# A change to a kernel

A Trainium2 kernel in Tile for eight cores. Each change is traced through the code before it is run; then its result is given, and at the end why.

## The inputs

From the reference program:

~~~python
D_MODEL = 1024
BATCH = 1
SEQ = 1024
DEPTH = 2
CHUNK = 64
N_MIXERS = 2
N_S5 = (DEPTH + 1) // 2
N_GLA = DEPTH // 2
S5_GROUP = 16
S5_GROUPS = D_MODEL // S5_GROUP
S5_STATE = 64
DT_MIN = 1e-3
DT_MAX = 1e-1
GLA_HEADS = 4
GLA_QK = D_MODEL // 2
GLA_DK = GLA_QK // GLA_HEADS
GLA_DV = D_MODEL // GLA_HEADS
GLA_GATE_RANK = 16
GLA_GATE_TAU = 16.0
GLA_IN = 2 * GLA_QK + D_MODEL + GLA_GATE_RANK + D_MODEL
D_FF = 4 * D_MODEL
EPS = 1e-6
kernel_name = "chunk_causal_s5_gla_hybrid"
~~~

The reference program's inputs, by name, type and shape, before any split over the cores:

~~~text
x: bfloat16 [1, 1024, 1024]
c: bfloat16 [1, 1024]
w_ada: bfloat16 [2, 1024, 6144]
b_ada: bfloat16 [2, 6144]
norm_mix: bfloat16 [2, 1024]
norm_mlp: bfloat16 [2, 1024]
s5_a_re: bfloat16 [1, 64, 64]
s5_a_im: bfloat16 [1, 64, 64]
s5_log_dt: bfloat16 [1, 64]
s5_b_re: bfloat16 [1, 64, 64, 16]
s5_b_im: bfloat16 [1, 64, 64, 16]
s5_c_re: bfloat16 [1, 64, 16, 64]
s5_c_im: bfloat16 [1, 64, 16, 64]
s5_d: bfloat16 [1, 1024]
s5_w_glu: bfloat16 [1, 1024, 2048]
gla_w_in: bfloat16 [1, 1024, 3088]
gla_w_gate2: bfloat16 [1, 16, 512]
gla_b_gate: bfloat16 [1, 512]
gla_g_norm: bfloat16 [1, 1024]
gla_w_out: bfloat16 [1, 1024, 1024]
w_ff1: bfloat16 [2, 1024, 4096]
w_ff2: bfloat16 [2, 4096, 1024]
norm_final: bfloat16 [1024]
~~~

## The kernel

This version passes the check below. Parts that the changes do not touch are left out, as marked.

~~~python
import math
from contextlib import ExitStack
import numpy as np
import concourse.bass as bass
import concourse.tile as tile
from concourse import mybir
from concourse.libnrt import PhysicalAddress
from concourse.replica_groups import get_dma_mask_from_physical, logical_to_physical_core_id
from concourse.kernels.custom_comms.mesh import tile_mesh_allgather_device, tile_mesh_alltoall_device
_R8 = ("core_a", "core_b", "hbm")
ALL = [list(range(8))]
BF = mybir.dt.bfloat16
F32 = mybir.dt.float32
ACT = mybir.ActivationFunctionType
OP = mybir.AluOpType
# ... lines 16 to 30 left out
def _route(arm, a, b):
    base = arm.logical - arm.logical % 8
    pa = logical_to_physical_core_id(base + a, arm.node_id_4)
    pb = logical_to_physical_core_id(base + b, arm.node_id_4)
    return PhysicalAddress.from_phys(pb, node_id=arm.node_id_4), get_dma_mask_from_physical(pa, pb)
def _const_tables():
# ... lines 37 to 52 left out
    cst = np.concatenate(
        [ident, rep, maskg, np.tile(pw, (128, 1)), np.tile(cidx, (128, 1)), mc, ms], axis=1
    ).astype(np.float32)
    seg = np.zeros((128, 128), np.float32)
    for j in range(8):
        for r in range(j + 1, 8):
            for c in range(16):
                seg[j * 16 + c, r * 16 + c] = 1.0
    seg = np.concatenate([seg, seg.T], axis=1).astype(np.float32)
    pm = np.zeros((8, 8), np.float32)
    for p in range(8):
        pm[p, p] = 1.0
    return cst, pm, seg
def kernel(tc: tile.TileContext, ins: dict, outs: list) -> None:
    nc = tc.nc
    cst_np, pm_np, seg_np = _const_tables()
    CW = cst_np.shape[1]
    cst_d = nc.inline_tensor(cst_np, name="cst_table")
    seg_d = nc.inline_tensor(seg_np, name="seg_table")
    pm_d = nc.inline_tensor(pm_np, name="pm_table")
    out = outs[0]
    with (
        tc.sbuf_pool(name="wp", bufs=1) as wp,
        tc.sbuf_pool(name="sb", bufs=1) as sb,
# ... lines 77 to 82 stand in the diff
            return wp.tile([128, 4096], BF, name="wchunk", tag="W", bufs=12)
        def PA(name="pa"):
# ... lines 85 to 91 stand in the diff
            keep = name in KEEP or (name[:2] in ("A_", "rv", "ss", "rs") and name not in ("rsx", "ssx", "rsx1", "sst"))
            return (sb if keep else phase[0]).tile(shape, dt, name=name, tag=tag or name, bufs=bufs)
        x = ins["x"]
        xv = x.rearrange("b (c s) d -> c (b s) d", s=8)
        cst = T([128, CW], F32, "cst")
# ... lines 97 to 103 left out
        xtb = T([128, 1024], BF, "xtb")
        pmb = T([128, 8], F32, "pmb")
        bre = ins["s5_b_re"][0].rearrange("g p h -> p g h")
        bim = ins["s5_b_im"][0].rearrange("g p h -> p g h")
        def dup(a):
            return a.unsqueeze(1).broadcast_to([8, 2, 64])
        nc.scalar.dma_start(arow[:, 0], dup(ins["s5_a_re"][0]))
        nc.sync.dma_start(prow1[0:8, :], ins["c"].rearrange("a (k p) -> (a k) p", p=128))
        nc.scalar.dma_start(arow[:, 1], dup(ins["s5_a_im"][0]))
        nc.sync.dma_start(prow1[8:9, :], ins["s5_d"][0:1, :])
        nc.scalar.dma_start(dtb[:], ins["s5_log_dt"][0:1, :].broadcast_to([128, 8]))
        nc.sync.dma_start(cst[:], cst_d[:, :])
        nc.scalar.dma_start(Craw[:, 0, :], ins["s5_c_re"][0].rearrange("g h p -> (g h) p"))
        nc.sync.dma_start(BB[0:64, 0], bre)
        nc.scalar.dma_start(Craw[:, 1, :], ins["s5_c_im"][0].rearrange("g h p -> (g h) p"))
# ... lines 119 to 121 left out
        nc.sync.dma_start(xtb[:], x[0, bass.ds(pid * 128, 128), :])
        ident32 = cst[:, 0:128]
        rep32 = cst[:, 128:256]
        maskg = cst[:, 256:264]
        pw = cst[:, 264:280]
        cidx = cst[:, 280:408]
        maskc = cst[:, 408:424]
        masks = cst[:, 424:432]
        big_dmas = []
        def sync_dep(d, on, why):
            tc.add_manual_dep(
                d.ins, on.ins.name,
# ... lines 134 to 136 left out
        def big_dma(dst, src, hold=None):
            half = dst.shape[1] // 2
            for sl in (slice(0, half), slice(half, 2 * half)):
                d = nc.sync.dma_start(dst[:, sl], src[:, sl])
                if hold is not None:
                    sync_dep(d, hold, "a message goes first")
                    hold = None
                if len(big_dmas) >= 3:
# ... lines 145 to 161 stand in the diff
            big_dma(
                t[:].rearrange("p (ko c) -> p ko c", ko=8),
                w2d[:, c0 : c0 + 512].rearrange("(ko p) c -> p ko c", p=128),
                hold,
            )
            return t[:].rearrange("p (ko c) -> p ko c", ko=8)
        def load_rows(w2d, r0):
            t = W()
            big_dma(
                t[:].rearrange("p (ko c) -> p ko c", ko=4),
                w2d[r0 : r0 + 512, :].rearrange("(ko p) c -> p ko c", p=128),
            )
            return t[:].rearrange("p (ko c) -> p ko c", ko=4)
        nfb = T([128, 1024], BF, "nfb")
# ... lines 176 to 188 stand in the diff
        nc.vector.memset(halfpi[:], math.pi / 2)
        half = T([128, 1], F32, "half")
        nc.vector.memset(half[:], 0.5)
        E = T([128, 8, 15, 16], BF, "E")
        zc = T([128, 8, 129], BF, "zc")
        zs = T([128, 8, 129], BF, "zs")
        nc.vector.memset(E[:, :, 8:15, :], 0.0)
        nc.vector.memset(zc[:, :, 0:1], 0.0)
        nc.vector.memset(zs[:, :, 0:1], 0.0)
        nc.gpsimd.dma_start(prow2[0:16, :], ins["norm_mix"].rearrange("a (k p) -> (a k) p", p=128))
        for l in range(2):
            nc.gpsimd.dma_start(
                prow2[44 + 6 * l : 50 + 6 * l, :],
                ins["b_ada"][l, bass.ds(pid * 768, 768)].rearrange("(k p) -> k p", p=128),
            )
        nc.gpsimd.dma_start(pmb[:], pm_d[bass.ds(pid, 1), :].broadcast_to([128, 8]))
        nc.gpsimd.dma_start(prow2[16:32, :], ins["norm_mlp"].rearrange("a (k p) -> (a k) p", p=128))
        nc.gpsimd.dma_start(prow2[32:40, :], ins["gla_g_norm"].rearrange("a (k p) -> (a k) p", p=128))
        nc.gpsimd.dma_start(prow2[40:44, :], ins["gla_b_gate"].rearrange("a (k p) -> (a k) p", p=128))
        identb = T([128, 128], BF, "identb")
        nc.vector.tensor_copy(identb[:], ident32)
        junkA = T([128, 1024], BF, "junkA")
        def rstd_of(dst, parts, width):
            v = T([128, width], F32, "rv", bufs=2)
            if len(parts) == 2:
                nc.gpsimd.tensor_scalar(v[:], parts[0], parts[1], EPS, OP.add, OP.add)
# ... lines 215 to 246 left out
        pv1 = T([128, 9], F32, "pv1")
# ... lines 248 to 268 left out
        ctn = T(gc, F32, "ctn")
# ... lines 270 to 279 left out
        csb = T([128, 8, 2], BF, "csb")
# ... lines 281 to 283 left out
        crn = T(gc, F32, "crn")
        ctr = T(gc, F32, "ctr")
# ... lines 286 to 289 left out
        ptt = PT("prowT_ps")
        nc.tensor.transpose(ptt[:, 8:64], prow2[:], identb[0:56, 0:56])
        CC = T([128, 3, 8, 16], BF, "CC")
# ... lines 293 to 297 left out
        Lr = T(g16, F32, "Lr")
        nc.vector.tensor_tensor(Lr[:], mag[:], pcos[:], OP.mult)
        Li = T(g16, F32, "Li")
        nc.vector.tensor_tensor(Li[:], mag[:], psin[:], OP.mult)
        fm = T([128, 3, 8], F32, "fm")
        nc.vector.tensor_scalar(
            fm[:, 0:3:2, :], Lr[:, :, 8].unsqueeze(1).broadcast_to([128, 2, 8]), -1.0, None, OP.add
        )
        nc.vector.tensor_copy(fm[:, 1, :], Li[:, :, 8])
# ... lines 307 to 309 left out
        nc.vector.tensor_tensor(f1[:], fm[:, 0:2], iv[:, 1:2, :].broadcast_to([128, 2, 8]), OP.mult)
        nc.vector.tensor_tensor(f2[:], fm[:, 1:3], iv[:, 2:4, :], OP.mult)
        nc.vector.tensor_tensor(ff[:], f1[:], f2[:], OP.add)
# ... lines 313 to 315 left out
        nc.vector.tensor_tensor(Bb[:], BB[:, 0:2], ff[:, 0].unsqueeze(1).unsqueeze(3).broadcast_to(b2), OP.mult)
        nc.vector.tensor_tensor(bt[:], BB[:, 1:3], ff[:, 1].unsqueeze(1).unsqueeze(3).broadcast_to(b2), OP.mult)
        nc.vector.tensor_tensor(Bb[:], Bb[:], bt[:], OP.add)
        V = T([128, 8, 8, 16], BF, "V")
        Wm = T([128, 8, 8, 16], BF, "Wm")
        hb = [128, 4, 8, 16]
        def outer(eng, L, p0, M_, hf, name):
            gs = slice(hf * 4, hf * 4 + 4)
            o = T(hb, BF, name, bufs=2)
            eng.tensor_tensor(
                o[:], L[:, gs, p0 : p0 + 8].unsqueeze(3).broadcast_to(hb), M_[:, gs, :].unsqueeze(2).broadcast_to(hb), OP.mult
            )
# ... lines 328 to 354 stand in the diff
                for ko in range(8):
                    wt = wada[l * 2 + ko // 4][:, 0:3072].rearrange("p (ko c) -> p ko c", ko=4)
                    nc.tensor.matmul(
                        pmod[:, 2 * b : 2 * b + 2],
                        wt[:, ko % 4, b * 128 : b * 128 + 128],
                        csb[:, ko, :],
                        start=(ko == 0),
                        stop=(ko == 7),
                    )
            return pmod
        pte = PT("e_ps")
        ptev = pte[:].rearrange("p (g c) -> p g c", g=8)
        ETt = T([128, 8, 192], BF, "ETt")
        pmod = mod_gemv(0)
# ... lines 369 to 389 stand in the diff
            if s % 4 == 3:
# ... lines 391 to 402 stand in the diff
                for t in range(8):
                    o = gg * 128 + t * 16
                    nc.tensor.matmul(
                        pm[:, o : o + 16],
                        E[:, g, 7 - t : 15 - t, :].rearrange("p j h -> p (j h)"),
                        Cn[:, g, :],
# ... lines 409 to 415 stand in the diff
        def usrc(g):
# ... lines 417 to 431 stand in the diff
        mv = mods[:].rearrange("p l r b -> p l (r b)")
        def vec(l, v):
            return mv[:, l, v * 8 : v * 8 + 8]
        Asc = {}
        def make_scales(l):
            for nm, v, base in (("mix", 1, 8), ("mlp", 4, 24)):
                a = T([128, 8], F32, "A_%s%d" % (nm, l))
                nc.vector.scalar_tensor_tensor(
# ... lines 440 to 445 stand in the diff
            own[:], pmo[:, 0:16].rearrange("p (v k) -> p v k", v=2), pmb[:].unsqueeze(1).broadcast_to([128, 2, 8]), OP.mult
        )
        nc.vector.tensor_reduce(osel[:], own[:], mybir.AxisListType.X, OP.add)
        nc.vector.scalar_tensor_tensor(ownv[:, 0:1], osel[:, 1:2], 1.0, nown[:], OP.add, OP.mult)
        nc.vector.tensor_copy(ownv[:, 1:2], osel[:, 0:1])
        dia = T([128, 3, 8], F32, "dia")
        d3 = [128, 3, 8]
        nc.vector.tensor_tensor(
            dia[:], maskg.unsqueeze(1).broadcast_to(d3), ownv[:].unsqueeze(2).broadcast_to(d3), OP.mult
# ... lines 455 to 460 stand in the diff
        nc.gpsimd.tensor_tensor(
            Dd[:], ident32.unsqueeze(1).broadcast_to(gc), gsd[:, 2, :].unsqueeze(2).broadcast_to(gc), OP.mult
        )
        for g in range(8):
            if g % 2 == 0:
                nc.vector.tensor_scalar(u[:, g, :], usrc(g), gsd[:, 0, g : g + 1], gsd[:, 1, g : g + 1], OP.mult, OP.add)
            else:
# ... lines 468 to 474 stand in the diff
        zt = T([128, 8, 8, 16], BF, "zt")
        pws = []
        for hf in range(2):
            pw1, pw2 = PA("w_ps"), PA("w2_ps")
            pws.append((pw1, pw2))
            for gg in range(4):
                g = hf * 4 + gg
# ... lines 482 to 487 stand in the diff
            nc.vector.tensor_tensor(zin[:, gs, :], p1, cosT[:, gs, :], OP.mult)
            nc.vector.tensor_tensor(zi2[:, gs, :], p2, sinT[:, gs, :], OP.mult)
            nc.vector.tensor_tensor(zin[:, gs, :], zin[:, gs, :], zi2[:, gs, :], OP.add)
        def scan_out(hf, eng):
            gs = slice(hf * 4, hf * 4 + 4)
            for g in range(hf * 4, hf * 4 + 4):
                nc.vector.tensor_tensor_scan(
                    z[:, g, :], mag[:, g, 15:16].broadcast_to([128, 128]), zin[:, g, :], 0.0, OP.mult, OP.add
                )
            eng.tensor_tensor(zc[:, gs, 1:129], z[:, gs, :], cosT[:, gs, :], OP.mult)
            eng.tensor_tensor(zs[:, gs, 1:129], z[:, gs, :], sinT[:, gs, :], OP.mult)
        def y_out(hf):
            py = PA("y_ps")
            for gg in range(4):
                g = hf * 4 + gg
# ... lines 503 to 505 left out
                nc.tensor.matmul(o, zc[:, g, 0:128], V[:, g].rearrange("p t h -> p (t h)"), start=False, stop=False)
                nc.tensor.matmul(o, zs[:, g, 0:128], Wm[:, g].rearrange("p t h -> p (t h)"), start=False, stop=True)
            return nc.scalar.activation(
                zt[:, :, hf * 4 : hf * 4 + 4, :].rearrange("p t g h -> p g t h"),
                py[:].rearrange("p (g t h) -> p g t h", g=4, t=8),
                ACT.Gelu_apprx_tanh,
            )
        rotate_in(0)
        scan_out(0, nc.gpsimd)
        y_out(0)
        rotate_in(1)
# ... lines 517 to 526 stand in the diff
        pmt1 = PA("modT_ps")
# ... lines 528 to 538 stand in the diff
        nc.gpsimd.memset(smask[:, :, 0:1], 0.0)
        gbuf = T([128, 8192], BF, "gbuf", tag="oa")
        gcur = [0]
        def carve(shape, name):
            n = int(np.prod(shape[1:]))
            v = gbuf[:, gcur[0] : gcur[0] + n]
            gcur[0] += n
            if len(shape) == 3:
                v = v.rearrange("p (a b) -> p a b", a=shape[1])
            elif len(shape) == 4:
                v = v.rearrange("p (a b c) -> p a b c", a=shape[1], b=shape[2])
# ... lines 550 to 576 stand in the diff
            for t in range(4):
                o = (hf * 4 + t) * 128
                nc.tensor.transpose(ptz[:, t * 128 : t * 128 + 128], zr[:, o : o + 128], identb[:])
            zsrc = ptz[:, 0:512].rearrange("p (t r c) -> p r c t", t=4, r=8)
            zdst = zT[:, :, :, hf * 4 : hf * 4 + 4]
            if hf == 0:
                nc.vector.tensor_copy(zdst, zsrc)
            else:
                nc.scalar.copy(zdst, zsrc)
        PIECES = ((0, 512), (512, 256), (768, 256))
        xr = T([128, 1024], F32, "xr")
        wglu = ins["s5_w_glu"][0]
        zk = [zT[:, k].rearrange("p c t -> p (c t)") for k in range(8)]
        ssq = T([128, 4], F32, "ssq", bufs=2)
        def square_piece(i, ss):
            o, w = PIECES[i]
            nc.scalar.activation(
                junkA[:, o : o + w], xr[:, o : o + w], ACT.Square, scale=1.0 / 32.0, accum_out=ss[:, i : i + 1]
            )
        def glu_out(i, sg, pvl):
# ... lines 597 to 606 stand in the diff
                nc.tensor.matmul(pgt[:], zk[k], wg[:, k, :], start=(k == 0), stop=(k == 7))
            th = T([128, 512], F32, "glu_th", tag="f0", bufs=2)
# ... lines 609 to 615 stand in the diff
                    nc.tensor.matmul(pvl[:], zk[k], wv[:, k, :], start=(k == 0), stop=(k == 7))
# ... lines 617 to 622 stand in the diff
                    pvl = PA("glu_v")
                    for k in range(8):
# ... lines 625 to 635 stand in the diff
            rs = T([128, 1], F32, "rs_row", bufs=2)
            nc.vector.tensor_scalar(s01[:], ss[:, 0:1], ss[:, 1:2], EPS, OP.add, OP.add)
            nc.vector.tensor_tensor(v[:], ss[:, 2:3], s01[:], OP.add)
# ... lines 639 to 648 stand in the diff
            nc.scalar.mul(hn2[:], xr[:, 640:1024], rs[:])
            pts = [PT("h_ps"), PT("h_ps2")]
            for k in range(8):
                hk = hn[:, k * 128 : k * 128 + 128] if k < 5 else hn2[:, k * 128 - 640 : k * 128 - 512]
                nc.tensor.transpose(pts[k // 5][:, k * 128 : k * 128 + 128], hk, identb[:])
            hT = T([128, 8, 128], BF, "hT", bufs=2)
            A = Asc[nm, l]
            sh = vec(l, vsh)
            for k in range(8):
                src = pts[k // 5][:, k * 128 : k * 128 + 128]
                if k < 5:
# ... lines 660 to 665 stand in the diff
            tt = T([128, 512], F32, "res_t", tag="f2", bufs=2)
# ... lines 667 to 674 stand in the diff
            for m in range(8):
                w1c = load_cols(w1, m * 512, holds.get(m))
                pa = PA("ff1")
                for mi in range(4):
                    for i, ko in enumerate(KO):
                        nc.tensor.matmul(
# ... lines 681 to 688 stand in the diff
                    aT[:, m * 4 : m * 4 + 4, :].rearrange("p a b -> p (a b)"), rl[:], rl[:], OP.mult
                )
            py = [PA("ff2")[:, 0:w] for _, w in PIECES]
            w2c = [load_rows(w2, kc * 512) for kc in range(8)]
            def mm(kk, i):
                o, w = PIECES[i]
                nc.tensor.matmul(
                    py[i], aT[:, kk, :], w2c[kk // 4][:, kk % 4, o : o + w], start=(kk == 0), stop=(kk == 31)
                )
            for kk in range(24):
                for i in range(3):
                    mm(kk, i)
            ss2 = T([128, 4], F32, "ssq", bufs=2)
            for i in range(3):
                for kk in range(24, 32):
# ... lines 704 to 717 stand in the diff
        glrT = T([16, 128], BF, "glrT")
        nc.vector.tensor_copy(glrT[:], pgl[0:16, 0:128])
        def heads_T(p, w, heads):
            for h in heads:
                for ko in range(8):
                    nc.tensor.matmul(
                        p[:, h * 128 : h * 128 + 128], w[:, ko, h * 128 : h * 128 + 128], hT[:, ko, :],
                        start=(ko == 0), stop=(ko == 7),
                    )
        def tok_proj(p, c0, hold=None):
            w = load_cols(win, c0, hold)
            for ko in range(8):
                nc.tensor.matmul(p[:], hT[:, ko, :], w[:, ko, :], start=(ko == 0), stop=(ko == 7))
        wk = load_cols(win, 512)
        pk = PA("k_ps")
        pga = ps.tile([128, 512], F32, name="gate_pre", tag="T", bufs=2)
        for h in range(4):
            nc.tensor.matmul(pga[:, h * 128 : h * 128 + 128], wg2[:, h * 128 : h * 128 + 128], glrT[:], start=True, stop=True)
        zg = T(h4, F32, "zg", tag="f0", bufs=2)
        nc.vector.tensor_tensor(
            zg[:], pga[:].rearrange("p (h t) -> p h t", h=4), pv[:, 48:52].unsqueeze(2).broadcast_to(h4), OP.add
        )
        za = T(h4, F32, "za", tag="f1", bufs=2)
        zb = T(h4, F32, "zb", tag="f2", bufs=2)
        nc.scalar.activation(za[:], zg[:], ACT.Tanh, scale=0.5)
        nc.vector.scalar_tensor_tensor(zb[:], za[:], -1.0, za[:], OP.mult, OP.max)
        lnv = T(h4, F32, "lnv", tag="f1", bufs=2)
# ... lines 745 to 747 left out
        gcs = T(h4, F32, "gcs", tag="f0", bufs=2)
        nc.vector.tensor_tensor_scan(
            gcs[:].rearrange("p h t -> p (h t)"), smask[:].rearrange("p h t -> p (h t)"),
            la[:].rearrange("p h t -> p (h t)"), 0.0, OP.mult, OP.add,
        )
        kx = T(h4, F32, "kx", tag="f1", bufs=2)
        nc.vector.tensor_tensor(kx[:], gcs[:, :, 127:128].broadcast_to(h4), gcs[:], OP.subtract)
# ... lines 755 to 757 left out
        nc.scalar.activation(kd[:], kx[:], ACT.Exp, scale=1.0 / 16.0)
        kx0 = T([128, 4, 64], F32, "kx0")
        nc.vector.tensor_tensor(kx0[:], gcs[:, :, 63:64].broadcast_to([128, 4, 64]), gcs[:, :, 0:64], OP.subtract)
        gtr = T([128, 4], F32, "gtr")
        tile_mesh_alltoall_device(tc, gtr[:], gtm[:], "R (S c) f -> S (R c) f", replica_groups=ALL, stream="decay")
        heads_T(pk, wk, range(4))
        vb = carve([128, 1024], "vb")
        pvv = [PA("v_ps") for _ in range(2)]
        for n in range(2):
            tok_proj(pvv[n], 1024 + n * 512)
        nc.scalar.copy(vb[:, 0:512], pvv[0][:])
        pk4 = pk[:].rearrange("p (h t) -> p h t", h=4)
        kT2 = carve(h4, "kT2")
        nc.vector.tensor_tensor(kT2[:], pk4, kd[:], OP.mult)
        nc.scalar.copy(vb[:, 512:1024], pvv[1][:])
        kd0 = T([128, 4, 64], BF, "kd0")
        nc.scalar.activation(kd0[:], kx0[:], ACT.Exp, scale=1.0 / 16.0)
# ... lines 775 to 786 stand in the diff
        for h in range(4):
            nc.tensor.matmul(
                pkv[h // 2][:, (h % 2) * 256 : (h % 2) * 256 + 256], ktok[:, h, :], vb[:, h * 256 : h * 256 + 256],
                start=True, stop=True,
            )
        pdg = PA("dg_ps")
        nc.tensor.matmul(pdg[:], segT, xg[:].rearrange("p h t -> p (h t)"), start=True, stop=True)
        pq = PA("q_ps")
        heads_T(pq, load_cols(win, 0), range(4))
        nc.scalar.copy(kvm[:, 0:512], pkv[0][:])
# ... lines 797 to 800 left out
        tile_mesh_alltoall_device(tc, kvr[:], kvm[:], "R (S c) f -> S (R c) f", replica_groups=ALL)
        wx = T(h4, BF, "wx")
        nc.scalar.activation(wx[:].rearrange("p h t -> p (h t)"), pdg[:], ACT.Exp, scale=1.0 / 16.0)
        nc.vector.tensor_tensor(wx[:], wx[:], segb[:].unsqueeze(1).broadcast_to(h4), OP.mult)
        nc.scalar.mul(qT[:].rearrange("p h t -> p (h t)"), pq[:], 128.0 ** -0.5)
        dd = T([128, 4, 2], F32, "dd")
        nc.scalar.activation(dd[:], gcs[:, :, 63:128:64], ACT.Exp, scale=1.0 / 16.0)
        srg = carve([128, 1024], "srg")
        ths = []
        def r_out(n, prr):
            th = T([128, 512], F32, "glu_th", tag="f0", bufs=2)
            nc.scalar.activation(th[:], prr[:], ACT.Tanh, scale=0.5)
            nc.vector.scalar_tensor_tensor(th[:], th[:], 1.0, prr[:], OP.add, OP.mult)
# ... lines 814 to 854 left out
        for h in (0, 1, 2, 3):
            nc.scalar.activation(
                junkA[:, 0:256], pos[h][:, 0:256], ACT.Square, scale=1.0 / 16.0, accum_out=ss4[:, h : h + 1]
# ... lines 858 to 862 left out
        ogT = T([128, 8, 128], BF, "hT", tag="hT", bufs=2)
        wout = ins["gla_w_out"][0]
        wos = [load_cols(wout, 0), load_cols(wout, 512)]
        pyo = [PA("wout_ps")[:, 0:w] for _, w in PIECES]
        for hp in range(2):
# ... lines 868 to 870 left out
            for k in range(4 * hp, 4 * hp + 4):
                nc.tensor.transpose(pto[:, (k % 4) * 128 : (k % 4) * 128 + 128], og[:, k * 128 : k * 128 + 128], identb[:])
            dst = ogT[:, 4 * hp : 4 * hp + 4, :].rearrange("p k t -> p (k t)")
            nc.scalar.copy(dst, pto[:, 0:512])
        ssq = T([128, 4], F32, "ssq", bufs=2)
        for i, (o, w) in enumerate(PIECES):
            oo = o % 512
            for k in range(8):
                nc.tensor.matmul(pyo[i], ogT[:, k, :], wos[o // 512][:, k, oo : oo + w], start=(k == 0), stop=(k == 7))
            residual_piece(pyo[i], i, gates[1, 2], ssq)
        ssq = mlp(1, ssq, None, {2: kv_out, 3: st_out})
# ... lines 882 to 904 stand in the diff
~~~

## The check

Each version is built for the chip and then run in the instruction-level simulator with its race detector on. The run must end, and the outputs must be finite and agree with the reference within bounds. A version can fail by a data race, a semaphore race, a deadlock, NaN or inf, wrong values, a read of memory that it has not written, or a refusal by the build. The simulator fills memory that was never written with NaN and refuses most reads of bytes that still belong to an earlier tile. Tile gives a tile its slot at its first write; tiles of one tag take their slots in the order in which the code first writes them, while other ready work may be reordered; a deadlock over slots is found when the kernel is built. The race detector takes semaphore waits and drains, with what follows from them, as order. Queue order serves between TensorE's matmuls and transposes, except in the row-tile case below; on another engine it does not order a compute instruction's write after an earlier compute instruction's read, whatever the distance. It also counts as data races, when nothing orders them, two engines on one PSUM bank and 32-partition quadrant, reads included; two matmuls from different row tiles of one tiling mode into one bank and quadrant; and two Pool instructions in which different Q7 cores both read or both write the same 16 partitions, the cores being counted from each operand's start partition. A wait on an engine's compute instruction covers its earlier compute instructions. Most reads of SBUF or PSUM bytes last written under another tensor's name are refused, padding included.

## Change 1, to the kernel above

~~~diff
--- before.py
+++ after.py
@@ -77,6 +77,7 @@
         tc.psum_pool(name="ps", bufs=1) as ps,
         ExitStack() as ctx,
         ExitStack() as sched,
+        ExitStack() as cblock,
     ):
         pid = nc.partition_id()
         def W():
@@ -85,7 +86,7 @@
             return ps.tile([128, 512], F32, name=name, tag="A", bufs=6)
         def PT(name="pt"):
             return ps.tile([128, 1024], BF, name=name, tag="T", bufs=2)
-        KEEP = {"cst", "identb", "pv", "neghalf", "half", "segt", "moda", "xtb", "junkA", "zr", "csb", "modo", "modm", "modo1", "modm1", "moda1", "mods", "nfb", "gnb", "wg2", "wglr"}
+        KEEP = {"cst", "identb", "pv", "neghalf", "half", "segt", "moda", "xtb", "junkA", "zr", "csb", "modo", "modm", "modo1", "modm1", "moda1", "mods", "nfb", "gnb", "wg2", "wglr", "gate02", "gate05", "ghl0", "ghl1", "rsx"}
         sched.enter_context(tc.manual_schedule(engines={ET.PE, ET.SP, ET.DVE, ET.Activation, ET.Pool}))
         phase = [ctx.enter_context(tc.sbuf_pool(name="s5p", bufs=1))]
         def T(shape, dt, name, tag=None, bufs=1):
@@ -145,17 +146,19 @@
                     sync_dep(d, big_dmas[-3], "bounded loads in flight")
                 big_dmas.append(d)
         wada = []
-        for l in range(2):
-            for kh in range(2):
-                t = W()
-                wada.append(t)
-                big_dma(
-                    t[:, 0:3072].rearrange("p (ko c) -> p ko c", ko=4),
-                    ins["w_ada"][l, kh * 512 : kh * 512 + 512, bass.ds(pid * 768, 768)].rearrange(
-                        "(ko p) c -> p ko c", p=128
-                    ),
-                )
-            if l == 0:
+        def load_wada(l, kh, hold=None):
+            t = W()
+            wada.append(t)
+            big_dma(
+                t[:, 0:3072].rearrange("p (ko c) -> p ko c", ko=4),
+                ins["w_ada"][l, kh * 512 : kh * 512 + 512, bass.ds(pid * 768, 768)].rearrange(
+                    "(ko p) c -> p ko c", p=128
+                ),
+                hold,
+            )
+        for l, kh in ((0, 0), (0, 1), (1, 0)):
+            load_wada(l, kh)
+            if kh == 1:
                 nc.sync.dma_start(xo[:], xv[:, :, bass.ds(pid * 128, 128)])
         def load_cols(w2d, c0, hold=None):
             t = W()
@@ -176,13 +179,8 @@
         gnb = T([128, 1024], BF, "gnb")
         wg2 = T([16, 512], BF, "wg2")
         wglr = T([128, 8, 16], BF, "wglr")
-        nc.sync.dma_start(wglr[:], ins["gla_w_in"][0, :, 2048:2064].rearrange("(ko p) c -> p ko c", p=128))
-        nc.sync.dma_start(wg2[:], ins["gla_w_gate2"][0])
         segt = T([128, 256], F32, "segt")
-        nc.sync.dma_start(segt[:], seg_d[:, :])
         seg, segT = segt[:, 0:128], segt[:, 128:256]
-        nc.sync.dma_start(gnb[:], ins["gla_g_norm"][0:1, :].broadcast_to([128, 1024]))
-        nc.sync.dma_start(nfb[:], ins["norm_final"][:].unsqueeze(0).broadcast_to([128, 1024]))
         neghalf = T([128, 8], F32, "neghalf")
         nc.vector.memset(neghalf[:], -0.5)
         halfpi = T([128, 1], F32, "halfpi")
@@ -328,27 +326,28 @@
             return o
         rsx1 = T([128, 1], F32, "rsx1")
         rstd_of(rsx1[:], [ssx[:]], 1)
+        pv = T([128, 64], F32, "pv")
+        nc.vector.tensor_copy(pv[:, 8:64], ptt[:, 8:64])
         rmask = T([128, 16], F32, "rmask")
         nc.vector.tensor_scalar(rmask[:], maskc, rsx1[:], None, OP.mult)
         prm = PA("rm_ps")
         nc.tensor.matmul(prm[0:16, 0:8], rmask[:], masks, start=True, stop=True)
         rrow = T([16, 8], F32, "rrow")
         rsx = T([128, 8], F32, "rsx")
+        moda = T([48, 128], F32, "moda")
+        moda1 = T([48, 128], F32, "moda1")
+        zr = T([128, 1024], BF, "zr")
+        cs5 = cblock.enter_context(
+            tc.collective(replica_groups=ALL, shared_outs=[rsx[:], moda[:], moda1[:], zr[:]], sems=4)
+        )
+        def s5_gather(k, dst, own):
+            n = cs5.remote_dma_broadcast_einops(dst, own, remote_sem=cs5.sems[k], repeat="R p f -> S (R p) f")
+            cs5.wait_inc(cs5.sems[k], n, acquire=[dst])
         e2 = [outer(nc.gpsimd, Li, 0, Bb[:, 1], hf, "e2") for hf in range(2)]
         e1 = [outer(nc.vector, Lr, 0, Bb[:, 0], hf, "e1") for hf in range(2)]
         nc.vector.tensor_copy(rrow[:], prm[0:16, 0:8])
-        tile_mesh_allgather_device(tc, rsx[:], rrow[:], "R p f -> S (R p) f", replica_groups=ALL)
+        s5_gather(0, rsx[:], rrow[:])
         nc.vector.tensor_tensor(E[:, 0:4, 0:8, :], e1[0][:], e2[0][:], OP.add)
-        nc.vector.tensor_tensor(ctr[:], ctn[:], crn[:], OP.subtract)
-        nc.vector.tensor_tensor(E[:, 4:8, 0:8, :], e1[1][:], e2[1][:], OP.add)
-        pv = T([128, 64], F32, "pv")
-        nc.vector.tensor_copy(pv[:, 8:64], ptt[:, 8:64])
-        nsel = T([128, 8], F32, "nsel")
-        nown = T([128, 1], F32, "nown")
-        nc.vector.tensor_tensor(nsel[:], pv[:, 8:16], pmb[:], OP.mult)
-        nc.vector.tensor_reduce(nown[:], nsel[:], mybir.AxisListType.X, OP.add)
-        ownv = T([128, 3], F32, "ownv")
-        nc.vector.tensor_copy(ownv[:, 2:3], pv1[:, 8:9])
         def mod_gemv(l):
             pmod = PA("mod_ps")
             for b in range(6):
@@ -369,21 +368,31 @@
         modo = T([128, 6], F32, "modo")
         nc.vector.tensor_tensor(modo[:], pmod[:, 0:12:2], pv[:, 52:58], OP.add)
         nc.vector.tensor_tensor(modo[:], pmod[:, 1:12:2], modo[:], OP.add)
+        nc.vector.tensor_tensor(E[:, 4:8, 0:8, :], e1[1][:], e2[1][:], OP.add)
         pmt = PA("modT_ps")
         nc.tensor.transpose(pmt[0:6, 0:128], modo[:], ident32)
         modm = T([6, 128], F32, "modm")
-        nc.vector.tensor_copy(modm[:], pmt[0:6, 0:128])
+        modm_out = nc.vector.tensor_copy(modm[:], pmt[0:6, 0:128])
+        load_wada(1, 1, modm_out)
+        nc.vector.tensor_tensor(ctr[:], ctn[:], crn[:], OP.subtract)
+        nsel = T([128, 8], F32, "nsel")
+        nown = T([128, 1], F32, "nown")
+        nc.vector.tensor_tensor(nsel[:], pv[:, 8:16], pmb[:], OP.mult)
+        nc.vector.tensor_reduce(nown[:], nsel[:], mybir.AxisListType.X, OP.add)
+        ownv = T([128, 3], F32, "ownv")
+        nc.vector.tensor_copy(ownv[:, 2:3], pv1[:, 8:9])
+        v1 = [outer(nc.vector, Lr, 8, CC[:, 0], hf, "v1") for hf in range(2)]
         nc.scalar.activation(crn[:], ctr[:], ACT.Abs)
         w1_, w2_ = [None, None], [None, None]
+        s5_gather(1, moda[:], modm[:])
         w1_[0] = outer(nc.gpsimd, Lr, 8, CC[:, 1], 0, "w1")
-        moda = T([48, 128], F32, "moda")
-        tile_mesh_allgather_device(tc, moda[:], modm[:], "R p f -> S (R p) f", replica_groups=ALL)
         for hf in range(2):
             gs = slice(hf * 4, hf * 4 + 4)
             for g in range(hf * 4, hf * 4 + 4):
                 nc.tensor.transpose(ptev[:, g], E[:, g, 0:8, :].rearrange("p j h -> p (j h)"), identb[:])
-            ett = nc.scalar.copy(ETt[:, gs, 0:128], ptev[:, gs])
-            nc.vector.tensor_scalar(ETt[:, gs, 128:192], ptev[:, gs, 0:64], -1.0, None, OP.mult)
+            nc.scalar.copy(ETt[:, gs, 0:128], ptev[:, gs])
+            if hf == 0:
+                nc.vector.tensor_scalar(ETt[:, gs, 128:192], ptev[:, gs, 0:64], -1.0, None, OP.mult)
         xn = T([128, 8, 8, 16], BF, "xn")
         for s in range(8):
             xos = xo[:, s, :].rearrange("p (g h) -> p g h", g=8)
@@ -391,12 +400,13 @@
                 nc.scalar.mul(xn[:, :, s, :], xos, rsx[:, s : s + 1])
             else:
                 nc.vector.tensor_scalar(xn[:, :, s, :], xos, rsx[:, s : s + 1], None, OP.mult)
+        nc.vector.tensor_scalar(ETt[:, 4:8, 128:192], ptev[:, 4:8, 0:64], -1.0, None, OP.mult)
         sinT = T(gc, BF, "sinT")
         nc.scalar.activation(sinT[:], ctr[:], ACT.Sin, scale=TWO_PI)
         cosT = T(gc, BF, "cosT")
         nc.scalar.activation(cosT[:], crn[:], ACT.Sin, scale=-TWO_PI, bias=halfpi[:])
         M = T([128, 8, 128], BF, "M")
-        for hf in range(2):
+        def m_half(hf):
             pm = PA("m_ps")
             for gg in range(4):
                 g = hf * 4 + gg
@@ -409,7 +419,11 @@
                         start=True,
                         stop=True,
                     )
+            return pm
+        def m_out(hf, pm):
             nc.scalar.copy(M[:, hf * 4 : hf * 4 + 4, :].rearrange("p g c -> p (g c)"), pm[:])
+        pm0 = m_half(0)
+        m_out(0, pm0)
         ptu = PT("u_ps")
         ptu2 = PT("u_ps2")
         u = T([128, 8, 128], BF, "u")
@@ -417,15 +431,6 @@
             return (ptu if g % 2 == 0 else ptu2)[:, g * 128 : g * 128 + 128]
         for g in range(8):
             nc.tensor.transpose(usrc(g), xn[:, g].rearrange("p s h -> p (s h)"), identb[:])
-        v1 = [outer(nc.vector, Lr, 8, CC[:, 0], hf, "v1") for hf in range(2)]
-        v2 = [outer(nc.vector, Li, 8, CC[:, 1], hf, "v2") for hf in range(2)]
-        w2_[0] = outer(nc.gpsimd, Li, 8, CC[:, 2], 0, "w2")
-        nc.gpsimd.tensor_tensor(Wm[:, 0:4], w1_[0][:], w2_[0][:], OP.add)
-        w1_[1] = outer(nc.gpsimd, Lr, 8, CC[:, 1], 1, "w1")
-        w2_[1] = outer(nc.gpsimd, Li, 8, CC[:, 2], 1, "w2")
-        nc.gpsimd.tensor_tensor(Wm[:, 4:8], w1_[1][:], w2_[1][:], OP.add)
-        for hf in range(2):
-            nc.vector.tensor_tensor(V[:, hf * 4 : hf * 4 + 4], v1[hf][:], v2[hf][:], OP.add)
         pmo = PA("mods_ps")
         nc.tensor.transpose(pmo[:, 0:48], moda[:], ident32[0:48, 0:48])
         mods = T([128, 2, 8, 6], F32, "mods")
@@ -440,6 +445,8 @@
                     a[:], vec(l, v), 1.0, pv[:, base + 8 * l : base + 8 * l + 8], OP.add, OP.mult
                 )
                 Asc[nm, l] = a
+        pm1 = m_half(1)
+        m_out(1, pm1)
         own = T([128, 2, 8], F32, "own")
         osel = T([128, 2], F32, "osel")
         nc.vector.tensor_tensor(
@@ -455,6 +462,38 @@
         )
         prep = PA("rep_ps")
         nc.tensor.matmul(prep[:, 0:24], rep32, dia[:].rearrange("p v g -> p (v g)"), start=True, stop=True)
+        nc.vector.tensor_copy(mods[:, 0], pmo[:, 0:48].rearrange("p (r b) -> p r b", r=8))
+        gates, ghl, gps = {}, {}, {}
+        def gate_split(l):
+            g2 = mv[:, l].rearrange("p (v k) -> p v k", v=6)[:, 2::3, :]
+            hl = T([128, 2, 2, 8], BF, "ghl%d" % l)
+            nc.vector.tensor_copy(hl[:, 0], g2)
+            nc.vector.tensor_tensor(hl[:, 1], g2, hl[:, 0], OP.subtract)
+            ghl[l] = hl
+        def gate_mm(l, v):
+            for n in range(2):
+                pg = PA("gate_ps")
+                for k in range(4):
+                    kb = n * 4 + k
+                    for i in range(2):
+                        nc.tensor.matmul(
+                            pg[:, k * 128 : k * 128 + 128],
+                            ghl[l][:, i, v // 3, kb : kb + 1].broadcast_to([128, 128]), identb[:],
+                            start=(i == 0), stop=(i == 1),
+                        )
+                gps[l, v, n] = pg
+        def gate_out(l, v, scale=1.0):
+            gt = T([128, 1024], F32, "gate%d%d" % (l, v))
+            for n in range(2):
+                nc.scalar.mul(gt[:, n * 512 : n * 512 + 512], gps[l, v, n][:], scale)
+            gates[l, v] = gt
+        v2 = [outer(nc.vector, Li, 8, CC[:, 1], 0, "v2")]
+        w2_[0] = outer(nc.gpsimd, Li, 8, CC[:, 2], 0, "w2")
+        nc.gpsimd.tensor_tensor(Wm[:, 0:4], w1_[0][:], w2_[0][:], OP.add)
+        w1_[1] = outer(nc.gpsimd, Lr, 8, CC[:, 1], 1, "w1")
+        w2_[1] = outer(nc.gpsimd, Li, 8, CC[:, 2], 1, "w2")
+        nc.gpsimd.tensor_tensor(Wm[:, 4:8], w1_[1][:], w2_[1][:], OP.add)
+        gate_split(0)
         gsd = T([128, 3, 8], F32, "gsd")
         nc.vector.tensor_copy(gsd[:].rearrange("p v g -> p (v g)"), prep[:, 0:24])
         Dd = T([128, 8, 128], BF, "Dd")
@@ -468,7 +507,9 @@
                 nc.scalar.activation(
                     u[:, g, :], usrc(g), ACT.Identity, scale=gsd[:, 0, g : g + 1], bias=gsd[:, 1, g : g + 1]
                 )
-        nc.vector.tensor_copy(mods[:, 0], pmo[:, 0:48].rearrange("p (r b) -> p r b", r=8))
+        v2.append(outer(nc.vector, Li, 8, CC[:, 1], 1, "v2"))
+        for hf in range(2):
+            nc.vector.tensor_tensor(V[:, hf * 4 : hf * 4 + 4], v1[hf][:], v2[hf][:], OP.add)
         z = T([128, 8, 128], BF, "z")
         zin = T([128, 8, 128], BF, "zin")
         zi2 = T([128, 8, 128], BF, "zi2")
@@ -482,6 +523,9 @@
                 nc.tensor.matmul(pw1[:, gg * 128 : gg * 128 + 128], ETt[:, g, 0:128], u[:, g, :], start=True, stop=True)
                 nc.tensor.matmul(pw2[:, gg * 128 : gg * 128 + 128], ETt[:, g, 64:192], u[:, g, :], start=True, stop=True)
         pmod1 = mod_gemv(1)
+        for v in (2, 5):
+            gate_mm(0, v)
+            gate_out(0, v, 0.5 if v == 2 else 1.0)
         def rotate_in(hf):
             gs = slice(hf * 4, hf * 4 + 4)
             p1, p2 = (p[:].rearrange("p (g c) -> p g c", g=4) for p in pws[hf])
@@ -517,10 +561,10 @@
         scan_out(1, nc.vector)
         gelu_out = y_out(1)
         make_scales(0)
-        zr = T([128, 1024], BF, "zr")
-        tile_mesh_alltoall_device(
-            tc, zr[:], zt[:].rearrange("p t g h -> p (t g h)"), "R (S c) f -> S (R c) f", replica_groups=ALL
-        )
+        n_a2a = cs5.remote_dma_broadcast_einops(
+            zr[:], zt[:].rearrange("p t g h -> p (t g h)"), remote_sem=cs5.sems[2], rearrange="R (S c) f -> S (R c) f"
+        )
+        cs5.wait_inc(cs5.sems[2], n_a2a, acquire=[zr[:]])
         modo1 = T([128, 6], F32, "modo1")
         nc.vector.tensor_tensor(modo1[:], pmod1[:, 0:12:2], pv[:, 58:64], OP.add)
         nc.vector.tensor_tensor(modo1[:], pmod1[:, 1:12:2], modo1[:], OP.add)
@@ -528,11 +572,10 @@
         nc.tensor.transpose(pmt1[0:6, 0:128], modo1[:], ident32)
         modm1 = T([6, 128], F32, "modm1")
         nc.vector.tensor_copy(modm1[:], pmt1[0:6, 0:128])
-        moda1 = T([48, 128], F32, "moda1")
-        tile_mesh_allgather_device(tc, moda1[:], modm1[:], "R p f -> S (R p) f", replica_groups=ALL)
+        s5_gather(3, moda1[:], modm1[:])
+        cblock.close()
         ctx.close()
         phase[0] = ctx.enter_context(tc.sbuf_pool(name="late", bufs=1, reuse_waits="tile"))
-        nc.gpsimd.tensor_scalar(gnb[:], gnb[:], 0.5, None, OP.mult)
         h4 = [128, 4, 128]
         smask = T(h4, F32, "smask")
         nc.gpsimd.memset(smask[:], 1.0)
@@ -550,27 +593,6 @@
             return v
         scT = carve([128, 4, 128], "scT")
         nc.gpsimd.memset(scT[64:128, :, 0:64], 0.0)
-        segb = T([128, 128], BF, "segb")
-        nc.gpsimd.tensor_copy(segb[:], seg)
-        gates = {}
-        def make_gate(l, v, scale):
-            g32 = T([128, 8], F32, "g32", bufs=2)
-            gb = T([128, 2, 8], BF, "gb", bufs=2)
-            nc.vector.tensor_scalar(g32[:], vec(l, v), scale, None, OP.mult)
-            nc.vector.tensor_copy(gb[:, 0], g32[:])
-            nc.vector.tensor_tensor(gb[:, 1], g32[:], gb[:, 0], OP.subtract)
-            gt = T([128, 1024], F32, "gate%d%d" % (l, v))
-            for n in range(2):
-                pg = PA("gate_ps")
-                for k in range(4):
-                    kb = n * 4 + k
-                    for i in range(2):
-                        nc.tensor.matmul(
-                            pg[:, k * 128 : k * 128 + 128], gb[:, i, kb : kb + 1].broadcast_to([128, 128]), identb[:],
-                            start=(i == 0), stop=(i == 1),
-                        )
-                nc.scalar.copy(gt[:, n * 512 : n * 512 + 512], pg[:])
-            gates[l, v] = gt
         zT = T([128, 8, 16, 8], BF, "zT")
         for hf in range(2):
             ptz = PT("z_ps")
@@ -597,10 +619,16 @@
             o, w = PIECES[i]
             nc.vector.tensor_tensor(sg, sg, pvl, OP.mult)
             nc.vector.tensor_tensor(xr[:, o : o + w], sg, xtb[:, o : o + w], OP.add)
+        def layer1_vectors():
+            pmo1 = PA("mods_ps")
+            nc.tensor.transpose(pmo1[:, 0:48], moda1[:], ident32[0:48, 0:48])
+            nc.vector.tensor_copy(mods[:, 1], pmo1[:, 0:48].rearrange("p (r b) -> p r b", r=8))
+            make_scales(1)
+            gate_split(1)
         sgs = []
         for n in range(2):
             ns = slice(n * 512, n * 512 + 512)
-            wg = load_cols(wglu, 1024 + n * 512, ett if n == 0 else None)
+            wg = load_cols(wglu, 1024 + n * 512, None)
             wv = load_cols(wglu, n * 512)
             pgt = PA("glu_g")
             for k in range(8):
@@ -609,7 +637,6 @@
             nc.scalar.activation(th[:], pgt[:], ACT.Tanh, scale=0.5)
             sg = T([128, 512], F32, "glu_sg", tag="f1", bufs=2)
             if n == 0:
-                make_gate(0, 2, 0.5)
                 nc.vector.scalar_tensor_tensor(sg[:], th[:], 1.0, gates[0, 2][:, ns], OP.add, OP.mult)
                 pvl = PA("glu_v")
                 for k in range(8):
@@ -617,6 +644,7 @@
                 glu_out(0, sg[:], pvl[:])
             else:
                 nc.vector.scalar_tensor_tensor(sg[:], th[:], 1.0, gates[0, 2][:, ns], OP.add, OP.mult)
+                layer1_vectors()
                 square_piece(0, ssq)
                 for i in (1, 2):
                     o = PIECES[i][0] - 512
@@ -625,11 +653,14 @@
                         nc.tensor.matmul(pvl[:, 0:256], zk[k], wv[:, k, o : o + 256], start=(k == 0), stop=(k == 7))
                     glu_out(i, sg[:, o : o + 256], pvl[:, 0:256])
                     square_piece(i, ssq)
-        def layer1_vectors():
-            pmo1 = PA("mods_ps")
-            nc.tensor.transpose(pmo1[:, 0:48], moda1[:], ident32[0:48, 0:48])
-            nc.vector.tensor_copy(mods[:, 1], pmo1[:, 0:48].rearrange("p (r b) -> p r b", r=8))
-            make_scales(1)
+        nc.sync.dma_start(wglr[:], ins["gla_w_in"][0, :, 2048:2064].rearrange("(ko p) c -> p ko c", p=128))
+        nc.sync.dma_start(wg2[:], ins["gla_w_gate2"][0])
+        nc.sync.dma_start(segt[:], seg_d[:, :])
+        nc.sync.dma_start(gnb[:], ins["gla_g_norm"][0:1, :].broadcast_to([128, 1024]))
+        nc.sync.dma_start(nfb[:], ins["norm_final"][:].unsqueeze(0).broadcast_to([128, 1024]))
+        segb = T([128, 128], BF, "segb")
+        nc.gpsimd.tensor_copy(segb[:], seg)
+        nc.gpsimd.tensor_scalar(gnb[:], gnb[:], 0.5, None, OP.mult)
         def rstd_of_row(ss, tag):
             s01 = T([128, 1], F32, "s01", bufs=2)
             v = T([128, 1], F32, "rv1", bufs=2)
@@ -639,10 +670,10 @@
             nc.gpsimd.tensor_tensor(rs[:], v[:], neghalf[:, 0:1], OP.pow)
             return rs
         KO = (0, 5, 1, 6, 2, 7, 3, 4)
-        def norm_T(l, nm, vsh, ss, filler=None):
+        def norm_T(l, nm, vsh, ss, gate=None):
             rs = rstd_of_row(ss, "%s%d" % (nm, l))
-            if filler is not None:
-                filler()
+            if gate is not None:
+                gate_mm(*gate)
             hn = T([128, 640], BF, "hn")
             hn2 = T([128, 384], BF, "hn2")
             nc.vector.tensor_scalar(hn[:], xr[:, 0:640], rs[:], None, OP.mult)
@@ -660,6 +691,8 @@
                     nc.vector.tensor_scalar(hT[:, k, :], src, A[:, k : k + 1], sh[:, k : k + 1], OP.mult, OP.add)
                 else:
                     nc.scalar.activation(hT[:, k, :], src, ACT.Identity, scale=A[:, k : k + 1], bias=sh[:, k : k + 1])
+            if gate is not None:
+                gate_out(*gate)
             return hT
         def residual_piece(py, i, gate, ss):
             o, w = PIECES[i]
@@ -667,8 +700,8 @@
             nc.vector.tensor_tensor(tt[:, 0:w], py, gate[:, o : o + w], OP.mult)
             nc.vector.tensor_tensor(xr[:, o : o + w], xr[:, o : o + w], tt[:, 0:w], OP.add)
             square_piece(i, ss)
-        def mlp(l, ss, filler=None, holds={}, inside=None):
-            hT = norm_T(l, "mlp", 3, ss, filler)
+        def mlp(l, ss, gate=None, holds={}):
+            hT = norm_T(l, "mlp", 3, ss, gate)
             w1 = ins["w_ff1"][l]
             w2 = ins["w_ff2"][l]
             aT = T([128, 32, 128], BF, "aT")
@@ -681,8 +714,6 @@
                             pa[:, mi * 128 : mi * 128 + 128], w1c[:, ko, mi * 128 : mi * 128 + 128], hT[:, ko, :],
                             start=(i == 0), stop=(i == 7),
                         )
-                if m == 2 and inside is not None:
-                    inside()
                 rl = T([128, 512], F32, "relu", bufs=2)
                 nc.scalar.activation(rl[:], pa[:], ACT.Relu)
                 nc.vector.tensor_tensor(
@@ -704,14 +735,9 @@
                     mm(kk, i)
                 residual_piece(py[i], i, gates[l, 5], ss2)
             return ss2
-        def inside_mlp0():
-            make_gate(0, 5, 1.0)
-            layer1_vectors()
-            make_gate(1, 2, 1.0)
-            make_gate(1, 5, 1.0)
-        ssq = mlp(0, ssq, None, {2: gelu_out}, inside_mlp0)
+        ssq = mlp(0, ssq, (1, 2), {0: gelu_out})
         win = ins["gla_w_in"][0]
-        hT = norm_T(1, "mix", 0, ssq)
+        hT = norm_T(1, "mix", 0, ssq, (1, 5))
         pgl = ps.tile([128, 512], F32, name="glr_ps", tag="T", bufs=2)
         for i, ko in enumerate(KO):
             nc.tensor.matmul(pgl[0:16, 0:128], wglr[:, ko, :], hT[:, ko, :], start=(i == 0), stop=(i == 7))
@@ -775,12 +801,12 @@
         ptk = PT("kt_ps")
         for h in range(4):
             nc.tensor.transpose(ptk[:, h * 128 : h * 128 + 128], kT2[:, h], identb[:])
+        ktok = carve([128, 4, 128], "ktok")
+        nc.vector.tensor_copy(ktok[:].rearrange("p h d -> p (h d)"), ptk[:, 0:512])
         xg = T(h4, F32, "xg", tag="f2", bufs=2)
         nc.vector.tensor_tensor(
             xg[:], seg.unsqueeze(1).broadcast_to(h4), gtr[:].unsqueeze(2).broadcast_to(h4), OP.mult
         )
-        ktok = carve([128, 4, 128], "ktok")
-        nc.vector.tensor_copy(ktok[:].rearrange("p h d -> p (h d)"), ptk[:, 0:512])
         qT = carve(h4, "qT")
         kvm = carve([128, 1024], "kvm")
         pkv = [PA("kv_ps") for _ in range(2)]
@@ -882,23 +908,26 @@
         rs = rstd_of_row(ssq, "fin")
         NP = 4
         on = T([128, NP, 1024 // NP], BF, "on")
-        oa = T([128, NP, 8, 1024 // NP], BF, "oa", tag="oa")
+        oa = T([128, NP, 7, 1024 // NP], BF, "oa", tag="oa")
         onf = on[:].rearrange("p n f -> p (n f)")
         for n in range(NP):
             ns = slice(n * 1024 // NP, (n + 1) * 1024 // NP)
             nc.vector.scalar_tensor_tensor(onf[:, ns], xr[:, ns], rs[:], nfb[:, ns], OP.mult, OP.mult)
-        outv = out[0].rearrange("(r p) (n f) -> p n r f", p=128, n=NP)
+        outv = out[0, 128:1024, :].rearrange("(r p) (n f) -> p n r f", p=128, n=NP)
         with tc.collective(replica_groups=ALL, shared_outs=[oa[:]], sems=NP) as cc:
             for arm in tc.SwitchCoreId([ET.Pool, ET.SP], n=128):
                 me = arm.logical % 8
-                to, mask = _route(arm, me, 0)
-                for n in range(NP):
-                    cc.remote_dma(
-                        oa[:, n, me, :], on[:, n, :], remote_sem=cc.sems[n],
-                        pid=to.pnc, routing_id=to.rid, dma_engine_mask=mask,
-                    )
-                if me == 0:
-                    total = sum(_route(arm, r, 0)[1].bit_count() for r in range(8))
+                if me > 0:
+                    to, mask = _route(arm, me, 0)
+                    for n in range(NP):
+                        cc.remote_dma(
+                            oa[:, n, me - 1, :], on[:, n, :], remote_sem=cc.sems[n],
+                            pid=to.pnc, routing_id=to.rid, dma_engine_mask=mask,
+                        )
+                else:
+                    cc.wait_entry_barrier(synchronizes=[oa[:]])
+                    total = sum(_route(arm, r, 0)[1].bit_count() for r in range(1, 8))
+                    nc.sync.dma_start(out[0, 0:128, :], onf)
                     for n in range(NP):
                         cc.wait_inc(cc.sems[n], total, acquire=[oa[:, n]])
                         nc.sync.dma_start(outv[:, n], oa[:, n])
~~~

### Trace

1. The diff, hunk by hunk.
 - `cblock` ExitStack is added. KEEP gains `gate02`, `gate05`, `ghl0`, `ghl1`, `rsx`.
 - The w_ada loads become `load_wada`. Three are issued up front; (1,1) comes later under hold `modm_out` (tag W, 12 slots).
 - DMAs of wglr, wg2, segt, gnb, nfb move from the start to after the GLU.
 - The `pv` copy moves earlier. One collective `cs5` opens with shared outs rsx, moda, moda1, zr and 4 semaphores. `s5_gather` replaces `tile_mesh_allgather_device`.
 - nsel/nown/ownv, ctr, v1, v2, w1, w2, the second E add and the ETt tail are reordered.
 - M is split into `m_half`/`m_out`. The mods copy moves earlier. `gate_split`/`gate_mm`/`gate_out` replace `make_gate` (tag A, 6 banks).
 - The all-to-all goes through `cs5.sems[2]`; `cblock.close()` precedes `ctx.close()`.
 - `layer1_vectors` moves into the GLU; `norm_T`/`mlp` take `gate`; hold index 2 becomes 0.
 - ktok and xg swap order. The final gather has 7 blocks, and core 0 stores its own rows directly.

2. W loads. `for l, kh in ((0, 0), (0, 1), (1, 0))` appends wada[0..2]; `load_wada(1, 1, modm_out)` appends wada[3]. `mod_gemv(0)` indexes `l * 2 + ko // 4` = 0,1 and `mod_gemv(1)` 2,3, traced after the append. Does the hold stall SP in a cycle? modm needs pmod (wada 0,1), pv and csb, whose loads precede the hold in SP or Pool order. Slots: 4 wada + 4 GLU = 8 of 12. No cycle there.

3. The delayed constants. `seg, segT = segt[:, 0:128], ...` only makes views. Printed readers: segb, xg and pdg (seg, segT), the gnb scaling, wglr at `pgl`, wg2 at `pga`, nfb at the end. Is any of them ahead of its DMA? The DMAs follow the GLU loop; `nc.gpsimd.tensor_copy(segb[:], seg)` and the gnb multiply come directly after them; wglr and wg2 are read after mlp(0). Every printed reader follows its write.

4. Moved S5 producers. pv is copied from ptt before modo, nsel and make_scales read it. ownv's column 2, nsel and nown are written before `ownv[:, 0:1]` uses nown. v2[0] is made before and v2[1] appended before the V loop. w1_[0] is made after gather 1, before its Wm add. `ETt[:, 4:8, 128:192]` is written before the w matmuls. `E[:, 4:8]` is added before the hf=1 transposes and m_half(1). All bytes are written before reads.

5. The T banks. pte is followed by ptu, then ptu2; with two slots ptu2 takes pte's bank. pte's last reader is the DVE ETt op, now after the xn ops. The u transposes need xn anyway, and xn needs only rsx and xo. No wait points back to the u transposes.

6. The A banks, counted pessimistically as strict rotation: prm 1, pmod 2, pmt 3, pm0 4, pmo 5, pm1 6, prep 1, pw1_0 2, pw2_0 3, pw1_1 4, pw2_1 5, pmod1 6, then gate02 halves 1 and 2, gate05 halves 3 and 4, y0 5, y1 6, pmt1 1.
 - pw2_1 waits for pmo's last read, the mods copy, which sits on DVE before gsd.
 - gate02 second half (2) waits for rotate_in(0); gate05 second half (4) waits for rotate_in(1).
 - Can DVE be stuck behind ACT's gate_out? DVE runs rotate_in(0), the scans of half 0, rotate_in(1). These need pws, cosT, sinT and mag; ACT wrote cosT and sinT before gate_out. DVE reaches rotate_in(1) without gate_out or gelu.
 - y0 (5) waits for rotate_in(1) as well. y1 (6) waits for pmod1's readers, the modo1 ops on DVE. Those follow scan_out(1) and make_scales(0), none of which reads y1 or zr. The chain closes without a cycle.

7. Gate arithmetic. `rearrange("p (v k) -> p v k", v=6)[:, 2::3, :]` on 48 columns picks v=2,5; `v // 3` gives 0,1. hl is [128,2,2,8]; hi is bf16(g2), lo is g2 minus hi. `gate_mm` sums both by accumulation, start at i=0, stop at i=1. Does start at block k+1 hurt block k? The Trainium skill's PSUM page says the first matmul's flag clears written-bits over the bank but not data; block k is already complete, so it stands. The 0.5 for gate02 now comes in `nc.scalar.mul`, a power of two. ACT may read PSUM and write SBUF. mods[:,0] is copied before gate_split(0).

8. Lifetime across pools. gate02 and gate05 are written before `ctx.close()` and read after it. KEEP holds both names, so they sit in `sb`; ghl0, rsx, moda, moda1 and zr likewise. gate12 and gate15 are first written in the late phase and live there. The sources rrow, modm, zt and modm1 are read by sends inside the block; `cblock.close()` comes before `ctx.close()`. The early phase gains about 8 KiB; the total cannot be formed from the printed lines, and the late phase loses as much as `sb` gains.

9. Semaphores of cs5. sems[0] rsx, [1] moda, [2] zr, [3] moda1: one transfer and one `wait_inc(..., n, acquire=[dst])` each. Could a fast peer's later gather satisfy an earlier wait? Its increments go to another semaphore, so no. The DMA page's warning about two transfers in flight on one semaphore does not apply. Shapes: 8×16=128 rows for rsx, 8×6=48 for moda and moda1. All cores issue the same order, and gather 3's input comes from DVE and PE, not from a later Pool step.

10. Pool order. Gather 0 needs rrow from DVE, whose earlier ops (pv, e1) do not need a later Pool op. Gather 1 needs modm; DVE before it needs e2, traced ahead of gather 0 on Pool. w1_[0] moved behind gather 1 is first needed by Wm. No cross wait.

11. Layer 1. `layer1_vectors()` runs in GLU n=1: it transposes moda1 (acquired by gather 3), writes mods[:,1], A_mix1, A_mlp1 and ghl1. `gate_mm(1, 2)` in mlp 0 and `gate_mm(1, 5)` in norm_T(1,"mix") follow. gates[0,5] exists for mlp 0; gates[1,2] and [1,5] before their residuals. Each pair of gate banks is freed by ACT muls after the hT ops, which do not need tag A. mlp 1 passes None. Hold 0 on gelu_out is an ACT instruction already earlier in the program.

12. ktok/xg. `carve` order among kT2, ktok, qT is unchanged, since xg is not carved; tag f2 order is unchanged. ktok waits only for the transposes.

13. Final gather. Cores 1..7 write `oa[:, n, me - 1, :]`, indices 0..6 of 7; outv starts at row 128, so r=me-1 lands on rows me*128. Core 0 stores `onf` to rows 0..127, disjoint. `total` sums r=1..7, matching the seven senders; the old self-send is gone from both sides. What holds peers off core 0's oa, which shares tag oa with gbuf, now that core 0 sends nothing? `cc.wait_entry_barrier(synchronizes=[oa[:]])` takes the barrier there explicitly, and the senders take theirs through the remote sends. oa shrinks to 14336 bytes against gbuf's 16384, so the slot size stays.

14. Weighing. No fault followed from any step. The riskiest new access is the set of writes into gate banks in the middle of the S5 stage; it closes at `rotate_in(1)`, which DVE reaches without ACT's gate_out. Second is core 0's receiving-only arm, closed by the explicit entry-barrier wait. The residual doubt is the builder's treatment of the long-lived `cs5` block, whose internals are not printed. The forecast is a pass.

Verdict before the run: it passes the check (chance of passing: 82 in 100).

### Result

The version passed the check.

## Why change 1 passed

A near version deadlocked:

~~~text
concourse.bass_interp.DeadlockException: Deadlock detected!
Tile u_ps2_436 (needed by I-439, InstMatmult from kernel.py::432) is waiting for a slot of tag 'T' of pool 'ps' (bufs=2); all of that tag's slots are held by e_ps_298, u_ps_435.
If the tiles on a line above must be live at the same time, raise bufs= for their tag or give some of them another tag.
Core 0, ins I-440, InstMatmult from kernel.py::432 deadlocked waiting for instruction I-439, InstMatmult from kernel.py::432 to start in instruction I-440
Core 0, ins I-441, InstMatmult from kernel.py::432 deadlocked waiting for instruction I-440, InstMatmult from kernel.py::432 to start in instruction I-441
[cut]
~~~

From that version to this one:

~~~diff
--- before.py
+++ after.py
@@ -401,4 +401,5 @@
             else:
                 nc.vector.tensor_scalar(xn[:, :, s, :], xos, rsx[:, s : s + 1], None, OP.mult)
+        nc.vector.tensor_scalar(ETt[:, 4:8, 128:192], ptev[:, 4:8, 0:64], -1.0, None, OP.mult)
         sinT = T(gc, BF, "sinT")
         nc.scalar.activation(sinT[:], ctr[:], ACT.Sin, scale=TWO_PI)
@@ -462,5 +463,4 @@
         prep = PA("rep_ps")
         nc.tensor.matmul(prep[:, 0:24], rep32, dia[:].rearrange("p v g -> p (v g)"), start=True, stop=True)
-        nc.vector.tensor_scalar(ETt[:, 4:8, 128:192], ptev[:, 4:8, 0:64], -1.0, None, OP.mult)
         nc.vector.tensor_copy(mods[:, 0], pmo[:, 0:48].rearrange("p (r b) -> p r b", r=8))
         gates, ghl, gps = {}, {}, {}
@@ -577,5 +577,4 @@
         ctx.close()
         phase[0] = ctx.enter_context(tc.sbuf_pool(name="late", bufs=1, reuse_waits="tile"))
-        nc.gpsimd.tensor_scalar(gnb[:], gnb[:], 0.5, None, OP.mult)
         h4 = [128, 4, 128]
         smask = T(h4, F32, "smask")
@@ -595,6 +594,4 @@
         scT = carve([128, 4, 128], "scT")
         nc.gpsimd.memset(scT[64:128, :, 0:64], 0.0)
-        segb = T([128, 128], BF, "segb")
-        nc.gpsimd.tensor_copy(segb[:], seg)
         zT = T([128, 8, 16, 8], BF, "zT")
         for hf in range(2):
@@ -662,4 +659,7 @@
         nc.sync.dma_start(gnb[:], ins["gla_g_norm"][0:1, :].broadcast_to([128, 1024]))
         nc.sync.dma_start(nfb[:], ins["norm_final"][:].unsqueeze(0).broadcast_to([128, 1024]))
+        segb = T([128, 128], BF, "segb")
+        nc.gpsimd.tensor_copy(segb[:], seg)
+        nc.gpsimd.tensor_scalar(gnb[:], gnb[:], 0.5, None, OP.mult)
         def rstd_of_row(ss, tag):
             s01 = T([128, 1], F32, "s01", bufs=2)
~~~

The near version broke at the second T-tag slot. With `bufs=2`, `ptu2 = PT("u_ps2")` needs the slot that `pte` holds, and `pte`'s last reader is `nc.vector.tensor_scalar(ETt[:, 4:8, 128:192], ptev[:, 4:8, 0:64], -1.0, None, OP.mult)`. Here that line stands directly after the `xn` loop, ahead of everything on DVE that needs `moda` or the u transposes' successors on TensorE.

In the near version the same line stood after the `prep` matmul. TensorE is hand-scheduled in code order: the u transposes come first, then `pmo`, then `prep`. On DVE the late line followed the `own`/`osel`/`dia` chain, which reads `pmo`. So the first transpose into `ptu2` waited for `pte`, `pte` waited for a DVE line behind readers of `pmo`, and `pmo`'s transpose stood behind the u transposes. The message names the slot part of this: `u_ps2_436` waits, slots held by `e_ps_298, u_ps_435`. That DVE order closed the cycle is read from the code; the printed message lists only the TensorE side.

The near version also had the `gnb` scaling and the `segb` copy before their DMAs in the code; the deadlock came first, so that effect is not run.

On a chip. No chip run of this version is shown, and a pass in the simulator leaves that open.

The trace in hindsight. The forecast was right. Step 5 decided it: `pte`'s last reader follows the `xn` operations and needs nothing behind the u transposes; the near run confirms that this slot was the weak place. Step 3 closed the other difference, `segb` and `gnb` after their DMAs.

In step 13, "the senders take theirs through the remote sends" is unprinted builder behaviour, so it rested on a guess; nothing shown makes it false. Step 8 rested on left-out lines for its space.

Step 8 also says "the late phase loses as much as `sb` gains": false. Two gates (8192 bytes per partition), `ghl0`, `ghl1` (64 each) and `rsx` (32) join `sb`, 8352 bytes; `rsx` came from the early phase, and the late phase loses the two gates and both buffers of `g32` and `gb`, 8320 bytes. The pass settles the space and the `cs5` block.

To carry over. When a PSUM tag has two slots and engines run in code order, find the last reader of the tile whose slot the next one takes, and check that nothing ahead of that reader on its engine waits for work queued behind the new tile's first write.
